# A change to a kernel

A Trainium2 kernel in Tile. Each change is traced through the code before it is run; then its result is given, and at the end why.

## The inputs

From the reference program:

~~~python
D_MODEL = 2048
BATCH = 1
SEQ = 256
DEPTH = 1
ATT_HEADS = 8
ATT_KV_HEADS = 2
HEAD_DIM = 128
IDX_HEADS = 8
IDX_DIM = 64
TOPK_MAX = 256
Q_BLOCK = 128
ROPE_THETA = 10000.0
ATT_SCALE = HEAD_DIM ** -0.5
IDX_SCALE = (IDX_HEADS * IDX_DIM) ** -0.5
HG_HEADS = 8
HG_KEY_DIM = 128
HG_VAL_DIM = 128
HG_CHUNK = 64
N_GROUPS = 4
EXPERTS_PER_GROUP = 8
N_EXPERTS = N_GROUPS * EXPERTS_PER_GROUP
EXPERT_FF = D_MODEL // 4
EPS = 1e-6
IN_SPLITS = (ATT_HEADS * HEAD_DIM, ATT_KV_HEADS * HEAD_DIM, ATT_KV_HEADS * HEAD_DIM,
             IDX_HEADS * IDX_DIM, IDX_DIM, IDX_HEADS,
             HG_HEADS * HG_KEY_DIM, HG_HEADS * HG_KEY_DIM, HG_HEADS * HG_VAL_DIM, HG_HEADS * HG_VAL_DIM,
             D_MODEL, D_MODEL)
IN_WIDTH = sum(IN_SPLITS)
kernel_name = 'hybrid_dsa_hgrn2_hmoe_block'
_first_inputs = setup_inputs
_narrow_inputs = setup_inputs
~~~

The reference program's inputs, by name, type and shape:

~~~text
x: float32 [1, 256, 2048]
c: float32 [1, 2048]
positions: int32 [1, 256]
w_ada: float32 [1, 2048, 12288]
b_ada: float32 [1, 12288]
g_norm1: float32 [1, 2048]
w_in: float32 [1, 2048, 10312]
g_head: float32 [1, 8, 128]
hg_lower_bounds: float32 [2, 1024]
w_attn_up: float32 [1, 1024, 2048]
w_hgrn_up: float32 [1, 1024, 2048]
w_out: float32 [1, 2048, 2048]
g_norm2: float32 [1, 2048]
w_router_group: float32 [1, 2048, 4]
b_router_group: float32 [1, 4]
w_router_expert: float32 [1, 2048, 32]
b_router_expert: float32 [1, 32]
w_exp_gate: float32 [1, 32, 2048, 512]
w_exp_up: float32 [1, 32, 2048, 512]
w_exp_down: float32 [1, 32, 512, 2048]
g_final: float32 [2048]
~~~

## The kernel

This version passes the check below. Parts that the changes do not touch are left out, as marked.

~~~python
from contextlib import ExitStack
import numpy as np
import concourse.bass as bass
from concourse import mybir
F32 = mybir.dt.float32
F32R = mybir.dt.float32r
I32 = mybir.dt.int32
AF = mybir.ActivationFunctionType
OP = mybir.AluOpType
AX = mybir.AxisListType
PSUM = bass.MemoryType.PSUM
D = 2048
S = 256
KT = D // 128
EPS = 1e-6
ATT_SCALE = 128 ** -0.5
IDX_SCALE = 512 ** -0.5
TOPK = 64
NEG = -1.0e30
LOWEST = -3.0e38
TAKEN = -3.3e38
C_HQ, C_HF, C_HI, C_HOG, C_GA, C_GH = 2120, 3144, 4168, 5192, 6216, 8264
N_EXP, CAP, FF = 32, 64, 512
FIRST_GROUPS = ((0, 2), (2, 2), (4, 4), (8, 4), (12, 4))
FIRST_DVE = (2, 3)
FIRST_HALVES = 1
FIRST_STEPS, PRODUCT_STEPS = 2, 1
ADA_SKIP = 6
ADA_MODES = "PPDDDDDDDDDDDDDD"
ADA_UNITS = []
for _b in range(0, 16, 2):
    _u = [(_b + i, q) for i in range(2) for q in range(4)]
    ADA_UNITS += _u if ADA_MODES[_b] == ADA_MODES[_b + 1] else sorted(_u, key=lambda x: x[1])
OUT_CHUNKS = tuple((512 * i, 512) for i in range(4))
GATE2_ROWS = ((), (), (0, 1), (2, 3))
FIRST_COLS = [(0, 512), (512, 512), (1024, 512), (1536, 292), (1828, 292), (2120, 512), (2632, 512),
              (C_HF, 512), (C_HI, 512), (C_HF + 512, 512), (C_HI + 512, 512)][:7 + 2 * FIRST_HALVES]
GATHERS = (2, 2) + (4,) * 7
DOWN_CHUNKS = OUT_CHUNKS
LAST_CHUNKS = DOWN_CHUNKS[:3] + ((1536, 256), (1792, 256))
R2, XG = 7, 22
def _two_pi():
    parts, rest = [], 2 * np.pi
    for _ in range(2):
        m, e = np.frexp(rest)
        p = float(np.ldexp(np.floor(m * 4096), e - 12))
        parts.append(p)
        rest -= p
    return parts + [float(np.float32(rest))]
TWO_PI = _two_pi()
K_ID, K_IOTA, K_KEEP = 0, 128, 192
K_U, K_V, K_SU, K_NC, K_INV, K_CH, K_N = 192, 320, 448, 576, 704, 800, 802
def constants():
    k = np.zeros((128, K_N), np.float32)
    i = np.arange(128)
    same = (i[:, None] // 64) == (i[None, :] // 64)
# ... lines 57 to 87 left out
PLACES = {}
# ... lines 89 to 92 left out
def packed(arrays):
    out = {n: np.empty(size, np.float32) for n, size in _end.items()}
    for (name, j, c, n), (_, off, shape) in PLACES.items():
        m = shape[1]
        w = arrays[name][0, 128 * j:128 * (j + m), c:c + n].reshape(m, 128, n)
        out[name][off:off + 128 * m * n] = w.transpose(1, 0, 2).reshape(-1)
    for name in ("w_exp_gate", "w_exp_up"):
        out[name] = np.ascontiguousarray(arrays[name][0].reshape(N_EXP, 4, 4, 128, FF).transpose(0, 1, 3, 2, 4))
    out["w_exp_down"] = np.ascontiguousarray(
        arrays["w_exp_down"][0].reshape(N_EXP, 4, 128, 4, 512).transpose(0, 3, 2, 1, 4))
    return out
class Block:
    def __init__(self, nc, tc, a):
        self.nc, self.tc, self.a = nc, tc, a
        with ExitStack() as ctx:
            self.ctx = ctx
            self.cst = ctx.enter_context(tc.tile_pool(name="cst", bufs=1))
            self.big = ctx.enter_context(tc.tile_pool(name="big", bufs=1))
            self.psum = ctx.enter_context(tc.tile_pool(name="ps", bufs=1, space=PSUM))
            self.n = 0
            self.sec = "a"
            with tc.tile_pool(name="dense", bufs=1, reuse_waits="tile") as self.dn:
# ... lines 115 to 120 left out
            with tc.tile_pool(name="moe", bufs=1, reuse_waits="tile") as self.moe:
                self.experts()
    def name(self, s):
        self.n += 1
        return f"{self.sec}_{s}{self.n}"
    def t8(self, shape, dt=F32):
        return self.big.tile(shape, dt, name=self.name("t8"), tag="t8", bufs=8)
    def t2(self, shape, dt=F32, tag="t2"):
        return self.dn.tile(shape, dt, name=self.name("t2"), tag=tag, bufs=25)
    def t1(self, shape, dt=F32):
        return self.dn.tile(shape, dt, name=self.name("t1"), tag="t1", bufs=6)
    def sm(self, shape, dt=F32):
        n = int(np.prod(shape[1:]))
        return self.dn.tile(shape, dt, name=self.name("sm"), tag="sm" if n <= 32 else "smm", bufs=40 if n <= 32 else 8)
    def keep(self, shape, dt=F32):
        return self.cst.tile(shape, dt, name=self.name("c"))
    def keepd(self, shape, dt=F32):
        return self.dn.tile(shape, dt, name=self.name("d"))
    def step(self, n=1):
        sec = self.sec
        for _ in range(n):
            while self.side:
                try:
                    next(self.side[0])
                    break
                except StopIteration:
                    self.side.pop(0)
        self.sec = sec
    def acc(self):
        return self.psum.tile([128, 512], F32, name=self.name("acc"), tag="acc", bufs=4)
    def misc(self):
        return self.psum.tile([128, 512], F32, name=self.name("ps"), tag="misc", bufs=3)
    def adabank(self):
        return self.psum.tile([128, 512], F32, name=self.name("ada"), tag="ada", bufs=1)
    def unit(self, key):
        array, off, shape = PLACES[key]
        t = self.big.tile(shape, F32, name=self.name("u"), tag="ring", bufs=4)
        n = int(np.prod(shape[1:]))
        self.nc.sync.dma_start(t.rearrange("p a b -> p (a b)"),
                               self.a[array][off:off + 128 * n].rearrange("(p n) -> p n", n=n))
        return t
    def rsqrt(self, v, n):
# ... lines 163 to 168 left out
        t, u = self.sm([128, 32]), self.sm([128, 32])
        for third in (True, False):
            nc.vector.tensor_mul(t[:, :n], y, v)
            nc.vector.tensor_mul(t[:, :n], t[:, :n], y)
            if third:
# ... lines 174 to 176 left out
                nc.vector.scalar_tensor_tensor(y, t[:, :n], 1.0, y, op0=OP.add, op1=OP.mult)
            else:
                nc.vector.tensor_scalar(t[:, :n], t[:, :n], -0.5, 1.5, op0=OP.mult, op1=OP.add)
                nc.vector.tensor_mul(y, y, t[:, :n])
        return y
    def mean_eps(self, ss, n):
        v = self.sm([128, 32])
        self.nc.vector.tensor_scalar(v[:, :ss.shape[-1]], ss, 1.0 / n, EPS, op0=OP.mult, op1=OP.add)
        return v[:, :ss.shape[-1]]
    def split_psum(self, ps, hi, lo, scale=1.0):
        nc = self.nc
        nc.scalar.activation(hi, ps, AF.Copy, scale=scale)
        if scale == 1.0:
            nc.vector.tensor_sub(lo, ps, hi.bitcast(F32))
        else:
            nc.vector.scalar_tensor_tensor(lo, ps, scale, hi.bitcast(F32), op0=OP.mult, op1=OP.subtract)
    def split_w(self, raw, n):
        nc = self.nc
        m = raw.shape[1]
        hi = self.dn.tile([128, m, n], F32R, name=self.name("wr"), tag="wr", bufs=3)
        lo = self.dn.tile([128, m, n], F32R, name=self.name("wl"), tag="wl", bufs=3)
        nc.scalar.activation(hi, raw, AF.Copy)
        nc.vector.tensor_sub(lo, raw, hi.bitcast(F32))
        return hi, lo
    def product(self, src, nk, c0, n, left, ps):
        nc = self.nc
        m = 1024 // n
        for u in range(nk // (2 * m)):
            raw = self.unit((src, 2 * m * u, c0, n))
            for q in range(2):
                hi, lo = self.split_w(raw[:, m * q:m * q + m, :], n)
                for jj in range(m):
                    j = m * (2 * u + q) + jj
# ... lines 210 to 214 left out
    def three(self, out, lr, ll, hi, lo, start, stop):
        mm = self.nc.tensor.matmul
        mm(out, lr, hi, start=start, stop=False)
        mm(out, lr, lo, start=False, stop=False)
        mm(out, ll, hi, start=False, stop=stop)
    def prepare(self):
# ... lines 221 to 225 left out
        crow = self.dn.tile([16, 128], F32, name="crow")
# ... lines 227 to 229 left out
        for t in range(2):
            x = self.t8([128, D])
            nc.sync.dma_start(x, a["x"][0, t * 128:(t + 1) * 128, :])
            self.xt.append(x)
        rows = self.dn.tile([128, 128], F32, name="rows")
# ... lines 235 to 238 left out
        grow = self.dn.tile([16, 128], F32, name="grow")
        q.dma_start(grow, a["g_final"].rearrange("(r f) -> r f", f=128))
        self.k, self.grow = k, grow
        self.ident = k[:, K_ID:K_ID + 128]
        self.U, self.V, self.SU, self.NC = [kd[:, i - K_KEEP:i - K_KEEP + 128] for i in (K_U, K_V, K_SU, K_NC)]
        self.inv = kd[:, K_INV - K_KEEP:K_INV - K_KEEP + 96]
# ... lines 245 to 251 left out
        ps = self.misc()
        nc.tensor.transpose(ps[:, :16], crow, self.ident[:16, :16])
        th = self.sm([128, 32])
        nc.scalar.activation(th[:, :16], ps[:, :16], AF.Tanh, scale=0.5)
        ca = self.keepd([128, 16])
        nc.vector.scalar_tensor_tensor(ca, th[:, :16], 1.0, ps[:, :16], op0=OP.add, op1=OP.mult)
# ... lines 258 to 267 left out
        ps = self.misc()
        nc.tensor.transpose(ps[:, :128], rows, self.ident)
        nc.vector.tensor_copy(cols, ps[:, :128])
        self.cols = cols
# ... lines 272 to 274 left out
    def first_norm(self):
        nc = self.nc
        self.yT = [self.t8([128, 8, 256]) for _ in range(2)]
        s1 = self.sm([128, 2])
        for t in range(2):
            ss = self.sm([128, 4])
            scr = self.misc()
            for c in range(4):
                nc.scalar.activation(scr, self.xt[t][:, c * 512:(c + 1) * 512], AF.Square, accum_out=ss[:, c:c + 1])
            nc.vector.tensor_reduce(s1[:, t:t + 1], ss, axis=AX.X, op=OP.add)
        r = self.rsqrt(self.mean_eps(s1, D), 2)
        for t in range(2):
            dg = self.t1([128, 128])
            nc.vector.tensor_scalar(dg, self.ident, r[:, t:t + 1], None, op0=OP.mult)
            for g in range(4):
# ... lines 290 to 314 left out
        ps = self.misc()
# ... lines 316 to 319 left out
        ps = self.misc()
# ... lines 321 to 323 left out
    def ada_columns(self, part, rhs):
        n, m = rhs.shape[-1], part.shape[-1] // 128
        ps = self.misc()
        for i in range(m):
            self.nc.tensor.matmul(ps[:, n * i:n * i + n], part[:, i * 128:(i + 1) * 128], rhs, start=True, stop=True)
        return ps[:, 0:m * n].rearrange("p (i r) -> p i r", r=n)
# ... lines 330 to 365 left out
    def gate_room(self, b):
        t = self.t2([128, 512])
        self.nc.gpsimd.memset(t, 0.0)
        c0 = (32 * 128, 80 * 128)[b // 12] + 512 * (b % 4)
        self.nc.gpsimd.dma_start(t[0:1, :], self.a["b_ada"][:, c0:c0 + 512])
        self.gates_in[b] = t
    def gate_rows(self, b, out):
        ps = self.misc()
        self.nc.tensor.matmul(ps, self.ones, self.gates_in[b], start=True, stop=True)
        self.nc.scalar.activation(out, ps, AF.Copy)
    def first_columns(self):
# ... lines 377 to 380 left out
        self.zi = [self.dn.tile([128, 584], F32, name=self.name("zi"), tag="zi", bufs=2) for _ in range(2)]
# ... lines 382 to 416 left out
        for g, (j0, nk) in enumerate(groups):
# ... lines 418 to 430 left out
            G = self.sm([128, nk, 2])
# ... lines 432 to 475 left out
    def forget(self, hh, z):
        nc = self.nc
        AB = []
# ... lines 479 to 484 left out
        A, B = AB
# ... lines 486 to 491 left out
    def left_h(self, j, t):
        s = slice(t * 128, (t + 1) * 128)
        return self.hr[j // 8][:, j % 8, s], self.hl[j // 8][:, j % 8, s]
# ... lines 495 to 534 left out
    def attention(self):
# ... lines 536 to 609 left out
        for t in range(2):
            nk = 128 * (t + 1)
            for g in range(2):
# ... lines 613 to 619 left out
                P = []
                for i2 in range(2):
# ... lines 622 to 628 left out
                    L = self.t2([128, 2, 256])
# ... lines 630 to 656 left out
    def dense_columns(self, c0):
        ps = [self.acc(), self.acc()]
        self.product("w_in", KT, c0, 512, self.left_h, ps)
        return ps
    def gate2(self, dst, ps, tmp):
        self.nc.scalar.activation(tmp, ps, AF.Tanh, scale=0.5)
        self.nc.vector.scalar_tensor_tensor(dst, tmp, 1.0, ps, op0=OP.add, op1=OP.mult)
    def middle_columns(self):
        self.sec = "hcol"
        nc, a = self.nc, self.a
        for hh in range(FIRST_HALVES, 2):
            self.forget(hh, self.dense_columns(C_HF + 512 * hh))
            ps = self.dense_columns(C_HI + 512 * hh)
            for t in range(2):
                v = self.t2([128, 512])
                nc.scalar.activation(v, ps[t], AF.Copy)
                self.v[t][hh] = v
        self.hog_columns()
# ... lines 675 to 677 left out
    def hog_columns(self):
        self.sec = "hog"
        nc, a = self.nc, self.a
        for hh in range(2):
            g = self.t2([128, 512])
            gh = a["g_head"].rearrange("o h v -> o (h v)")[:, hh * 512:(hh + 1) * 512]
            nc.gpsimd.dma_start(g, gh.to_broadcast([128, 512]))
            nc.vector.tensor_scalar(g, g, 0.5, None, op0=OP.mult)
            ps = self.dense_columns(C_HOG + 512 * hh)
# ... lines 687 to 691 left out
    def heads(self, x):
        return x.rearrange("p (h d) -> p h d", d=128)
    def hgrn(self):
# ... lines 695 to 699 left out
        for i in range(2):
            m = self.t2([128, 4, 128])
            nc.gpsimd.memset(m, 0.0)
            attm.append(m)
        self.yhT = [self.t8([128, 8, 256], F32R) for _ in range(2)]
        state = [None, None]
        late = []
        for hh in range(2):
            for t in range(2):
# ... lines 709 to 715 left out
                cum, rest, last = self.misc(), self.misc(), self.misc()
                mm(cum, self.U, lf, start=True, stop=True)
                mm(rest, self.V, lf, start=True, stop=True)
                for h in range(4):
                    mm(last[:, 2 * h:2 * h + 2], lf[:, h * 128:(h + 1) * 128], self.half, start=True, stop=True)
                qd, kd, ke = self.t2([128, 512]), self.t2([128, 512]), self.t2([128, 512])
                dec = self.sm([128, 4, 2])
                nc.scalar.activation(qd, cum, AF.Exp)
                nc.scalar.activation(kd, cum, AF.Exp, scale=-1.0)
                nc.scalar.activation(ke, rest, AF.Exp)
                nc.scalar.activation(dec, last[:, 0:8].rearrange("p (h c) -> p h c", c=2), AF.Exp)
# ... lines 727 to 731 left out
                T = []
                for src in (qd, kd):
                    ps = self.misc()
                    for h in range(4):
                        nc.tensor.transpose(ps[:, h * 128:(h + 1) * 128], src[:, h * 128:(h + 1) * 128], self.ident)
                    d = self.t2([128, 4, 128])
                    nc.scalar.activation(d, self.heads(ps), AF.Copy)
                    T.append(d)
                qdT, kdT = T
                ps = self.misc()
                for h in range(4):
                    mm(ps[:, h * 128:(h + 1) * 128], kdT[:, h, :], qdT[:, h, :], start=True, stop=True)
                am = attm[hh]
                nc.vector.copy_predicated(am, keepm[:, None, :].to_broadcast([128, 4, 128]), self.heads(ps))
                yield
                self.sec = "hgrn"
                o = self.misc()
                for h in range(4):
                    mm(o[:, h * 128:(h + 1) * 128], am[:, h, :], v[:, h * 128:(h + 1) * 128], start=h == 0,
                       stop=False, skip_group_check=True)
                for c in range(2):
                    rows = slice(64 * c, 64 * c + 64)
                    st = state[hh]
                    if st is not None:
                        for h in range(4):
                            mm(o[rows, h * 128:(h + 1) * 128], qdT[:, h, rows], st[:, h, :], start=False, stop=True,
                               skip_group_check=True)
                    if t == 1 and c == 1:
                        break
                    up = self.misc()
                    for h in range(4):
                        mm(up[:, h * 128:(h + 1) * 128], ke[rows, h * 128:(h + 1) * 128], v[rows, h * 128:(h + 1) * 128],
                           start=True, stop=True)
                    new = self.t2([128, 4, 128])
                    if st is None:
                        nc.vector.tensor_copy(new, self.heads(up))
                    else:
                        for h in range(4):
                            nc.vector.scalar_tensor_tensor(new[:, h, :], st[:, h, :], dec[:, h, c:c + 1],
# ... lines 771 to 774 left out
                on = self.t2([128, 4, 128])
                nc.scalar.activation(on, self.heads(o), AF.Copy)
                s2 = self.t1([128, 128])
                ss = self.sm([128, 4])
                for h in range(4):
                    nc.scalar.activation(s2, on[:, h, :], AF.Square, accum_out=ss[:, h:h + 1])
                r = self.rsqrt(self.mean_eps(ss, 128), 4)
                late.append((t, hh, on, r))
                yield
        for t, hh, on, r in late:
# ... lines 785 to 791 left out
            for h in range(4):
                nc.tensor.transpose(ps[:, h * 128:(h + 1) * 128], on[:, h, :], self.ident)
            s = slice(t * 128, (t + 1) * 128)
            self.split_psum(self.heads(ps), self.yhT[0][:, 4 * hh:4 * hh + 4, s], self.yhT[1][:, 4 * hh:4 * hh + 4, s])
            yield
    def spread(self, col, ps):
        nc = self.nc
        dg = self.t2([128, 512])
        for i in range(4):
            nc.vector.tensor_scalar(dg[:, i * 128:(i + 1) * 128], self.ident, col[:, i:i + 1], None, op0=OP.mult)
        nc.tensor.matmul(ps, self.ones, dg, start=True, stop=True)
    def gates(self):
        self.sec = "gate"
        self.sig = [[None] * 8 for _ in range(2)]
        for c in range(8):
            ps = self.dense_columns(C_GA + 512 * c)
            for t in range(2):
                g = self.t2([128, 512])
                self.nc.scalar.activation(g, ps[t], AF.Tanh, scale=0.5)
                self.sig[t][c] = g
    def left_of(self, pair):
        def left(j, t):
            s = slice(t * 128, (t + 1) * 128)
            return pair[0][:, j, s], pair[1][:, j, s]
        return left
    def left_m(self, j, t):
        s = slice(t * 128, (t + 1) * 128)
        return self.mT[j // 8][0][:, j % 8, s], self.mT[j // 8][1][:, j % 8, s]
    def merge(self):
        self.sec = "up"
        nc, a = self.nc, self.a
        self.sec = "up"
        self.mT = [[self.t8([128, 8, 256], F32R) for _ in range(2)] for _ in range(2)]
        for c in range(4):
            for k, (w, left) in enumerate((("w_attn_up", self.yaT), ("w_hgrn_up", self.yhT))):
# ... lines 827 to 831 left out
            for t in range(2):
# ... lines 833 to 835 left out
                for i in range(4):
                    nc.tensor.transpose(ps[:, i * 128:(i + 1) * 128], m[:, i * 128:(i + 1) * 128], self.ident)
                s = slice(t * 128, (t + 1) * 128)
                g, j = c // 2, 4 * (c % 2)
                self.split_psum(self.heads(ps), self.mT[g][0][:, j:j + 4, s], self.mT[g][1][:, j:j + 4, s], scale=0.5)
    def router_weights(self):
        nc, a = self.nc, self.a
        q = nc.sync
        wr = self.keepd([128, KT, 36])
        q.dma_start(wr[:, :, 0:4], a["w_router_group"][0].rearrange("(j p) e -> p j e", p=128))
        q.dma_start(wr[:, :, 4:36], a["w_router_expert"][0].rearrange("(j p) e -> p j e", p=128))
        br = self.keepd([128, 36])
        q.dma_start(br[:, 0:4], a["b_router_group"].to_broadcast([128, 4]))
        q.dma_start(br[:, 4:36], a["b_router_expert"].to_broadcast([128, 32]))
        self.wr, self.br = wr, br
        self.rev = self.keepd([128, 8])
        nc.vector.tensor_scalar(self.rev, self.k[:, K_IOTA:K_IOTA + 8], -1.0, 8.0, op0=OP.mult, op1=OP.add)
    def router_bias(self):
        nc = self.nc
        sh2, G2 = self.mod["sh2"], self.mod["sc2"]
        nc.vector.tensor_mul(G2, G2, self.cols[:, 112:128])
        tr = self.sm([128, 36])
        nc.vector.tensor_scalar(tr, self.wr[:, 0, :], sh2[:, 0:1], None, op0=OP.mult)
        for j in range(1, KT):
            nc.vector.scalar_tensor_tensor(tr, self.wr[:, j, :], sh2[:, j:j + 1], tr, op0=OP.mult, op1=OP.add)
        ps = self.misc()
        nc.tensor.matmul(ps[:, 0:36], self.ones, tr, start=True, stop=True)
        nc.vector.tensor_add(self.br, self.br, ps[:, 0:36])
        nc.vector.tensor_mul(self.wr, self.wr, G2[:, :, None].to_broadcast([128, KT, 36]))
    def project(self):
        self.sec = "out"
        nc, a = self.nc, self.a
        self.router_bias()
        self.x2 = [self.t8([128, D]) for _ in range(2)]
        self.gt2 = self.t8([128, D])
        chunks = OUT_CHUNKS
        ss = [self.sm([128, len(chunks)]) for _ in range(2)]
        rt = self.misc()
        for c, (c0, n) in enumerate(chunks):
            s = slice(c0, c0 + n)
            if c0 % 512 == 0:
                gt = self.t2([128, 512])
# ... lines 878 to 880 left out
            for i in GATE2_ROWS[c]:
                self.gate_rows(12 + i, self.gt2[:, 512 * i:512 * i + 512])
            x2 = []
            for t in range(2):
                x = self.t2([128, n])
                nc.gpsimd.dma_start(x, a["x"][0, t * 128:(t + 1) * 128, s])
                x2.append(self.x2[t][:, s])
                nc.vector.tensor_mul(x2[t], ps[t][:, :n], gt[:, c0 % 512:c0 % 512 + n])
                nc.vector.tensor_add(x2[t], x2[t], x)
                scr = self.t2([128, n])
                nc.scalar.activation(scr, x2[t], AF.Square, accum_out=ss[t][:, c:c + 1])
            for t in range(2):
                tp = self.misc()
                for i in range(n // 128):
                    nc.tensor.transpose(tp[:, i * 128:(i + 1) * 128], x2[t][:, i * 128:(i + 1) * 128], self.ident)
                xT = self.t2([128, n])
                if t:
                    nc.vector.tensor_copy(xT, tp[:, :n])
                else:
                    nc.scalar.activation(xT, tp[:, :n], AF.Copy)
                for i in range(n // 128):
                    nc.tensor.matmul(rt[:, 64 * t:64 * t + 36], xT[:, i * 128:(i + 1) * 128], self.wr[:, c0 // 128 + i, :],
                                     start=c == 0 and i == 0 and t == 0, stop=c == len(chunks) - 1 and i == n // 128 - 1,
                                     skip_group_check=True)
        rstd = self.keep([128, 2])
        v = self.sm([128, 2])
        for t in range(2):
            nc.vector.tensor_reduce(v[:, t:t + 1], ss[t], axis=AX.X, op=OP.add)
        r = self.rsqrt(self.mean_eps(v, D), 2)
        nc.vector.tensor_copy(rstd, r)
        self.rstd = rstd
        assert self.ada_i == 64
        self.route(rt)
    def route(self, rt):
        self.sec = "route"
        nc = self.nc
        V = nc.vector
        T = lambda n, m: self.sm([128, n, m])
        g, e = T(2, 4), T(8, 8)
        for t in range(2):
            for out, c0, n in ((e[:, 4 * t:4 * t + 4, :].rearrange("p g e -> p (g e)"), 4, 32), (g[:, t, :], 0, 4)):
                V.scalar_tensor_tensor(out, rt[:, 64 * t + c0:64 * t + c0 + n], self.rstd[:, t:t + 1], self.br[:, c0:c0 + n],
                                       op0=OP.mult, op1=OP.add)
        def first(v, r, n):
            mx, eq, m = T(r, 1), T(r, n), T(r, 1)
            V.tensor_reduce(mx, v, axis=AX.X, op=OP.max)
            V.tensor_tensor(eq, v, mx.to_broadcast([128, r, n]), op=OP.is_equal)
            V.tensor_mul(eq, eq, self.rev[:, None, 0:n].to_broadcast([128, r, n]))
            V.tensor_reduce(m, eq, axis=AX.X, op=OP.max)
            V.tensor_tensor(eq, eq, m.to_broadcast([128, r, n]), op=OP.is_equal)
            return mx, eq
        m1, o1 = first(e, 8, 8)
        gmax, og = first(g, 2, 4)
        e2 = T(8, 8)
        V.scalar_tensor_tensor(e2, o1, LOWEST, e, op0=OP.mult, op1=OP.add)
        eg = T(2, 4)
        V.tensor_sub(eg, g, gmax.to_broadcast([128, 2, 4]))
        nc.scalar.activation(eg, eg, AF.Exp)
        m2, o2 = first(e2, 8, 8)
        pg = T(2, 1)
        V.tensor_reduce(pg, eg, axis=AX.X, op=OP.add)
# ... lines 942 to 944 left out
        comb8 = self.comb.rearrange("p t (g e) -> p (t g) e", e=8)
        og1 = og.rearrange("p t g -> p (t g)")[:, :, None].to_broadcast([128, 8, 8])
        V.tensor_add(sel8, o1, o2)
        V.tensor_mul(sel8, sel8, og1)
# ... lines 949 to 952 left out
        V.tensor_scalar(den, ex, 1.0, None, op0=OP.add)
        d24 = den.rearrange("p (t g) o -> p t (g o)", t=2)
        V.tensor_mul(d24, d24, pg.to_broadcast([128, 2, 4]))
        V.reciprocal(den, den)
        V.tensor_mul(d24, d24, og)
        V.tensor_mul(comb8, o2, ex.to_broadcast([128, 8, 8]))
        V.tensor_add(comb8, comb8, o1)
        V.tensor_mul(comb8, comb8, den.to_broadcast([128, 8, 8]))
        pos = self.misc()
        su = self.SU
        nc.tensor.matmul(pos[:, 0:32], su, sel[:, 0, :], start=True, stop=True)
        nc.tensor.matmul(pos[:, 32:64], su, sel[:, 1, :], start=False, stop=False, skip_group_check=True)
        nc.tensor.matmul(pos[:, 32:64], self.ones, sel[:, 0, :], start=False, stop=True, skip_group_check=True)
        self.pos = self.keep([128, 2, 32])
        V.scalar_tensor_tensor(self.pos, pos[:, 0:64].rearrange("p (t e) -> p t e", t=2), 1.0, sel, op0=OP.add, op1=OP.mult)
        V.tensor_scalar(self.pos, self.pos, -1.0, None, op0=OP.add)
        self.over = self.keep([128, 2, 32])
        V.tensor_scalar(self.over, self.pos, float(CAP) - 0.5, None, op0=OP.is_gt)
        cnt = self.sm([128, 1])
        V.tensor_reduce(cnt, self.over.rearrange("p t e -> p (t e)"), axis=AX.X, op=OP.add)
        V.tensor_mul(self.over, self.over, self.comb)
        ps = self.misc()
        nc.tensor.matmul(ps[:, 0:1], self.ones, cnt, start=True, stop=True)
        self.flag = self.keep([128, 1], I32)
        V.tensor_copy(self.flag, ps[:, 0:1])
    def room(self, shape):
        tag, pool = self.ring_order[self.ring_i % len(self.ring_order)]
        self.ring_i += 1
        bufs = {"ring": 4, "t8": 8, "ring2": R2}[tag]
        return pool.tile(shape, F32, name=self.name("u"), tag=tag, bufs=bufs)
    def slot(self, src, shape):
        t = self.room(shape)
        if shape[2] == 512:
            self.nc.sync.dma_start(t.rearrange("p j f -> p (j f)"), src.rearrange("p j f -> p (j f)"))
        else:
            self.nc.sync.dma_start(t, src)
        return t
    def mt(self, shape, tag, bufs):
        return self.moe.tile(shape, F32, name=self.name(tag), tag=tag, bufs=bufs)
    def experts(self):
        self.sec = "moe"
        nc, a = self.nc, self.a
        V = nc.vector
        mm = nc.tensor.matmul
        self.ring_i = 0
        self.ring_order = [("ring", self.big)] * 4 + [("t8", self.big)] * 3 + [("ring2", self.moe)] * R2
        self.z = [self.t8([128, D]) for _ in range(2)]
        gt2 = self.gt2
        iota = self.k[:, K_IOTA:K_IOTA + CAP]
        wg, wu, wd = a["w_exp_gate"], a["w_exp_up"], a["w_exp_down"]
        waiting = None
        for g4, ge in enumerate(GATHERS):
            first = sum(GATHERS[:g4])
            P = []
            for t in range(2):
                p = self.mt([128, ge, CAP], "P", 4)
                for i in range(ge):
                    e = first + i
                    V.tensor_scalar(p[:, i, :], iota, self.pos[:, t, e:e + 1], self.rstd[:, t:t + 1], op0=OP.is_equal, op1=OP.mult)
                P.append(p.rearrange("p e s -> p (e s)"))
            xg = []
            if g4:
                self.gather(P, xg, KT)
            for pr in range(ge // 2):
                e0 = first + 2 * pr
                gT = []
                for i in range(2):
                    e = e0 + i
                    sl = slice((2 * pr + i) * CAP, (2 * pr + i + 1) * CAP)
                    gu = self.acc()
                    for u in range(4):
                        wgu = [self.slot(w[e, u], [128, 4, FF]) for w in (wg, wu)]
                        self.gather(P, xg, 4 * u + 4)
                        for jj in range(4):
                            j = 4 * u + jj
                            for k in range(2):
                                mm(gu[64 * k:64 * k + 64, :], xg[j][:, sl], wgu[k][:, jj, :], start=j == 0, stop=j == KT - 1,
                                   skip_group_check=True)
                    gs = self.mt([128, FF], "gu", 2)
                    V.tensor_copy(gs, gu)
                    ps = self.misc()
                    for f in range(4):
                        nc.tensor.transpose(ps[:, f * 128:(f + 1) * 128], gs[:, f * 128:(f + 1) * 128], self.ident)
                    v = ps.rearrange("p (f s) -> p f s", f=4)
                    si = self.mt([128, 4, CAP], "si", 2)
                    nc.scalar.activation(si, v[:, :, 0:CAP], AF.Silu)
                    h = self.mt([128, 4, CAP], "hT", 4)
                    V.tensor_mul(h, si, v[:, :, CAP:2 * CAP])
                    gT.append(h)
                ps = self.misc()
                for t in range(2):
                    p = self.mt([128, 2, CAP], "Pc", 4)
                    for i in range(2):
                        V.tensor_scalar(p[:, i, :], iota, self.pos[:, t, e0 + i:e0 + i + 1], self.comb[:, t, e0 + i:e0 + i + 1],
                                        op0=OP.is_equal, op1=OP.mult)
                    nc.tensor.transpose(ps[:, t * 128:(t + 1) * 128], p.rearrange("p e s -> p (e s)"), self.ident)
                sc = self.mt([128, 256], "S", 2)
                nc.scalar.activation(sc, ps[:, 0:256], AF.Copy)
                if e0 == N_EXP - 2:
                    self.prepare_finish()
                last = e0 == N_EXP - 2
                for c0, n in LAST_CHUNKS if last else DOWN_CHUNKS:
                    s = slice(c0, c0 + n)
                    wdd = [self.slot(wd[e0 + i, c0 // 512, :, :, c0 % 512:c0 % 512 + n], [128, 4, n]) for i in range(2)]
                    yp = self.acc()
                    for f in range(4):
                        for i in range(2):
                            mm(yp[64 * i:64 * i + 64, :n], gT[i][:, f, :], wdd[i][:, f, :], start=f == 0, stop=f == 3,
                               skip_group_check=True)
                    ys = self.mt([128, n], "ys", 4)
                    V.tensor_mul(ys, yp[:, :n], gt2[:, s])
                    if waiting:
                        self.scatter(*waiting)
                    waiting = (sc, ys, c0, n, e0)
                if last:
                    self.scatter(*waiting)
        self.overflow(wg, wu, wd, gt2)
        self.finish()
    def overflow(self, wg, wu, wd, gt2):
        nc, tc = self.nc, self.tc
        V = nc.vector
        mm = nc.tensor.matmul
        n = nc.values_load(self.flag[0:1, 0:1], min_val=0, max_val=2 * S)
        with tc.If(n > 0):
            P = []
            for t in range(2):
                p = self.mt([128, 2, 128], "P", 4)
                V.memset(p, 0.0)
                V.tensor_scalar(p[:, t, :], self.ident, self.rstd[:, t:t + 1], None, op0=OP.mult)
                P.append(p.rearrange("p e s -> p (e s)"))
            self.ring_i, self.ring_order = 0, [("ring", self.big)] * 2
            room = [self.room([128, 8, 256]) for _ in range(2)]
            self.ring_i, self.ring_order = 0, [("ring2", self.moe)] * R2
            xg = self.gather(P, [], KT, [room[j // 8][:, j % 8, :] for j in range(KT)])
            with tc.For_i(0, N_EXP, 1) as e:
                pg = [self.acc(), self.acc()]
                pu = [self.acc(), self.acc()]
                one = bass.ds(e, 1)
                for u in range(4):
                    wgu = [self.slot(w[one, u].rearrange("o p j f -> p (o j) f"), [128, 4, FF]) for w in (wg, wu)]
                    for jj in range(4):
                        j = 4 * u + jj
                        for t in range(2):
                            for k, ps in ((0, pg), (1, pu)):
                                mm(ps[t], xg[j][:, t * 128:(t + 1) * 128], wgu[k][:, jj, :], start=j == 0, stop=j == KT - 1)
                hT = []
                for t in range(2):
                    h = self.mt([128, FF], "ys", 4)
                    nc.scalar.activation(h, pg[t], AF.Silu)
                    V.tensor_mul(h, h, pu[t])
                    ps = self.misc()
                    for f in range(4):
                        nc.tensor.transpose(ps[:, f * 128:(f + 1) * 128], h[:, f * 128:(f + 1) * 128], self.ident)
                    x = self.mt([128, FF], "gu", 2)
                    V.tensor_copy(x, ps)
                    hT.append(x)
                for c in range(4):
                    s = slice(512 * c, 512 * c + 512)
                    w = self.slot(wd[one, c].rearrange("o p j d -> p (o j) d"), [128, 4, 512])
                    for t in range(2):
                        ps = self.misc()
                        for f in range(4):
                            mm(ps, hT[t][:, f * 128:(f + 1) * 128], w[:, f, :], start=f == 0, stop=f == 3)
                        y = self.mt([128, 512], "ys", 4)
                        V.tensor_mul(y, ps, gt2[:, s])
                        z = self.z[t][:, s]
                        V.scalar_tensor_tensor(z, y, self.over[:, t, one], z, op0=OP.mult, op1=OP.add)
            for c0, n in LAST_CHUNKS:
                self.scale_columns(c0, n)
    def gather(self, P, xg, upto, room=None):
        nc = self.nc
        n = P[0].shape[-1]
        while len(xg) < upto:
            j = len(xg)
            ps = self.misc()
            for t in range(2):
                nc.tensor.matmul(ps[:, 0:n], self.x2[t][:, j * 128:(j + 1) * 128], P[t], start=t == 0, stop=t == 1)
            x = room[j] if room else self.mt([128, n], "xg", XG)
            nc.scalar.activation(x, ps[:, 0:n], AF.Identity, scale=self.mod["sc2"][:, j:j + 1], bias=self.mod["sh2"][:, j:j + 1])
            xg.append(x)
        return xg
    def scatter(self, sc, ys, c0, n, e0):
        s = slice(c0, c0 + n)
        for t in range(2):
            ps = self.misc()
            self.nc.tensor.matmul(ps[:, :n], sc[:, t * 128:(t + 1) * 128], ys, start=True, stop=True)
            self.nc.vector.tensor_add(self.z[t][:, s], (self.z if e0 else self.x2)[t][:, s], ps[:, :n])
        if e0 == N_EXP - 2:
            self.scale_columns(c0, n)
    def rows_of(self, col):
        dg = self.mt([128, 512], "ys", 4)
        for i in range(4):
            self.nc.vector.tensor_scalar(dg[:, i * 128:(i + 1) * 128], self.ident, col[:, i:i + 1], None, op0=OP.mult)
        ps = self.acc()
        self.nc.tensor.matmul(ps, self.ones, dg, start=True, stop=True)
        return ps
    def prepare_finish(self):
        nc = self.nc
        self.zg = [self.t8([128, D]) for _ in range(2)]
        self.ring_i, self.ring_order = 0, [("ring", self.big)] * 4 + [("ring2", self.moe)] * R2
        self.ss = [self.mt([128, len(LAST_CHUNKS)], "ss", 2) for _ in range(2)]
        self.gf = []
        for c in range(4):
            ps = self.rows_of(self.gfin[:, 4 * c:4 * c + 4])
            for i in range(2):
                x = self.mt([128, 256], "xg", XG)
                nc.scalar.activation(x, ps[:, 256 * i:256 * i + 256], AF.Copy)
                self.gf.append(x)
    def scale_columns(self, c0, n):
        nc = self.nc
        c = [c for c, _ in LAST_CHUNKS].index(c0)
        for t in range(2):
            scr = self.mt([128, n], "ys", 4)
            nc.scalar.activation(scr, self.z[t][:, c0:c0 + n], AF.Square, accum_out=self.ss[t][:, c:c + 1])
        for t in range(2):
            for b in range(c0, c0 + n, 256):
                nc.vector.tensor_mul(self.zg[t][:, b:b + 256], self.z[t][:, b:b + 256], self.gf[b // 256])
    def finish(self):
        self.sec = "fin"
        nc, a = self.nc, self.a
        V = nc.vector
        v = self.mt([128, 2], "s2", 2)
        for t in range(2):
            V.tensor_reduce(v[:, t:t + 1], self.ss[t], axis=AX.X, op=OP.add)
        self.sm = lambda shape, dt=F32: self.moe.tile(shape, dt, name=self.name("sm"), tag="sm", bufs=8)
        r = self.rsqrt(self.mean_eps(v, D), 2)
        for c in range(4):
            s = slice(512 * c, 512 * c + 512)
            nc.scalar.activation(self.zg[0][:, s], self.zg[0][:, s], AF.Copy, scale=r[:, 0:1])
            V.tensor_scalar(self.zg[1][:, s], self.zg[1][:, s], r[:, 1:2], None, op0=OP.mult)
            for t in range(2):
                nc.sync.dma_start(a["out"][0, t * 128:(t + 1) * 128, s], self.zg[t][:, s])
def body(nc, tc, a):
    Block(nc, tc, a)
_INS = ["x", "c", "positions", "w_ada", "b_ada", "g_norm1", "w_in", "g_head", "hg_lower_bounds", "w_attn_up", "w_hgrn_up",
        "w_out", "g_norm2", "w_router_group", "b_router_group", "w_router_expert", "b_router_expert",
        "w_exp_gate", "w_exp_up", "w_exp_down", "g_final"]
def kernel(**inputs):
    import concourse.bacc as bacc
    import concourse.tile as tile
    from concourse.bass_utils import run_bass_kernel_spmd
    nc = bacc.Bacc("TRN2", target_bir_lowering=False, num_devices=1)
# ... lines 1195 to 1197 left out
    a = {n: nc.dram_tensor(n, v.shape, mybir.dt.from_np(v.dtype), kind="ExternalInput").ap() for n, v in arrays.items()}
    a["out"] = nc.dram_tensor("out", (1, S, D), F32, kind="ExternalOutput").ap()
    with tile.TileContext(nc) as tc:
        body(nc, tc, a)
    r = run_bass_kernel_spmd(nc, [arrays], core_ids=[0])
    return r.results[0]["out"]
~~~

## The check

Each version is built for the chip and then run in the instruction-level simulator with its race detector on. The run must end, and the outputs must be finite and agree with the reference within bounds. A version can fail by a data race, a semaphore race, a deadlock, NaN or inf, wrong values, a read of memory that it has not written, or a refusal by the build. The simulator fills memory that was never written with NaN and refuses most reads of bytes that still belong to an earlier tile. Tile gives a tile its slot at its first write; tiles of one tag take their slots in the order in which the code first writes them, while other ready work may be reordered; a deadlock over slots is found when the kernel is built. The race detector takes semaphore waits and drains, with what follows from them, as order. Queue order serves between TensorE's matmuls and transposes, except in the row-tile case below; on another engine it does not order a compute instruction's write after an earlier compute instruction's read, whatever the distance. It also counts as data races, when nothing orders them, two engines on one PSUM bank and 32-partition quadrant, reads included; two matmuls from different row tiles of one tiling mode into one bank and quadrant; and two Pool instructions in which different Q7 cores both read or both write the same 16 partitions, the cores being counted from each operand's start partition. A wait on an engine's compute instruction covers its earlier compute instructions. Most reads of SBUF or PSUM bytes last written under another tensor's name are refused, padding included.

## Change 1, to the kernel above

~~~diff
--- before.py
+++ after.py
@@ -38,7 +38,7 @@
 GATHERS = (2, 2) + (4,) * 7
 DOWN_CHUNKS = OUT_CHUNKS
 LAST_CHUNKS = DOWN_CHUNKS[:3] + ((1536, 256), (1792, 256))
-R2, XG = 7, 22
+R2, XG = 7, 18
 def _two_pi():
     parts, rest = [], 2 * np.pi
     for _ in range(2):
@@ -910,6 +910,11 @@
         nc.vector.tensor_copy(rstd, r)
         self.rstd = rstd
         assert self.ada_i == 64
+        self.xs = [[self.t8([128, D], F32R) for _ in range(2)] for _ in range(2)]
+        for c in range(4):
+            for t in range(2):
+                s = slice(512 * c, 512 * c + 512)
+                nc.scalar.activation(self.xs[t][0][:, s], self.x2[t][:, s], AF.Copy, scale=rstd[:, t:t + 1])
         self.route(rt)
     def route(self, rt):
         self.sec = "route"
@@ -975,6 +980,11 @@
         nc.tensor.matmul(ps[:, 0:1], self.ones, cnt, start=True, stop=True)
         self.flag = self.keep([128, 1], I32)
         V.tensor_copy(self.flag, ps[:, 0:1])
+        for c in range(4):
+            for t in range(2):
+                s = slice(512 * c, 512 * c + 512)
+                V.scalar_tensor_tensor(self.xs[t][1][:, s], self.x2[t][:, s], self.rstd[:, t:t + 1],
+                                       self.xs[t][0][:, s].bitcast(F32), op0=OP.mult, op1=OP.subtract)
     def room(self, shape):
         tag, pool = self.ring_order[self.ring_i % len(self.ring_order)]
         self.ring_i += 1
@@ -987,16 +997,16 @@
         else:
             self.nc.sync.dma_start(t, src)
         return t
-    def mt(self, shape, tag, bufs):
-        return self.moe.tile(shape, F32, name=self.name(tag), tag=tag, bufs=bufs)
+    def mt(self, shape, tag, bufs, dt=F32):
+        return self.moe.tile(shape, dt, name=self.name(tag), tag=tag, bufs=bufs)
     def experts(self):
         self.sec = "moe"
         nc, a = self.nc, self.a
         V = nc.vector
         mm = nc.tensor.matmul
         self.ring_i = 0
-        self.ring_order = [("ring", self.big)] * 4 + [("t8", self.big)] * 3 + [("ring2", self.moe)] * R2
-        self.z = [self.t8([128, D]) for _ in range(2)]
+        self.ring_order = [("ring", self.big)] * 4 + [("t8", self.big)] * 1 + [("ring2", self.moe)] * R2
+        self.z = self.x2
         gt2 = self.gt2
         iota = self.k[:, K_IOTA:K_IOTA + CAP]
         wg, wu, wd = a["w_exp_gate"], a["w_exp_up"], a["w_exp_down"]
@@ -1005,10 +1015,10 @@
             first = sum(GATHERS[:g4])
             P = []
             for t in range(2):
-                p = self.mt([128, ge, CAP], "P", 4)
+                p = self.mt([128, ge, CAP], "P", 4, F32R)
                 for i in range(ge):
                     e = first + i
-                    V.tensor_scalar(p[:, i, :], iota, self.pos[:, t, e:e + 1], self.rstd[:, t:t + 1], op0=OP.is_equal, op1=OP.mult)
+                    V.tensor_scalar(p[:, i, :], iota, self.pos[:, t, e:e + 1], None, op0=OP.is_equal)
                 P.append(p.rearrange("p e s -> p (e s)"))
             xg = []
             if g4:
@@ -1046,8 +1056,11 @@
                         V.tensor_scalar(p[:, i, :], iota, self.pos[:, t, e0 + i:e0 + i + 1], self.comb[:, t, e0 + i:e0 + i + 1],
                                         op0=OP.is_equal, op1=OP.mult)
                     nc.tensor.transpose(ps[:, t * 128:(t + 1) * 128], p.rearrange("p e s -> p (e s)"), self.ident)
-                sc = self.mt([128, 256], "S", 2)
-                nc.scalar.activation(sc, ps[:, 0:256], AF.Copy)
+                sc = self.mt([128, 256], "S", 2, F32R)
+                V.tensor_scalar(sc, ps[:, 0:256], 0.0, None, op0=OP.is_gt)
+                scr = self.mt([128, 256], "Sw", 2)
+                cw = self.mt([128, 1], "cw", 2)
+                nc.scalar.activation(scr, ps[:, 0:256], AF.Copy, accum_out=cw)
                 if e0 == N_EXP - 2:
                     self.prepare_finish()
                 last = e0 == N_EXP - 2
@@ -1059,8 +1072,11 @@
                         for i in range(2):
                             mm(yp[64 * i:64 * i + 64, :n], gT[i][:, f, :], wdd[i][:, f, :], start=f == 0, stop=f == 3,
                                skip_group_check=True)
-                    ys = self.mt([128, n], "ys", 4)
-                    V.tensor_mul(ys, yp[:, :n], gt2[:, s])
+                    raw = self.mt([128, n], "ys", 2)
+                    V.scalar_tensor_tensor(raw, yp[:, :n], cw, gt2[:, s], op0=OP.mult, op1=OP.mult)
+                    ys = [self.mt([128, n], "yp", 4, F32R) for _ in range(2)]
+                    nc.scalar.activation(ys[0], raw, AF.Copy)
+                    V.tensor_sub(ys[1], raw, ys[0].bitcast(F32))
                     if waiting:
                         self.scatter(*waiting)
                     waiting = (sc, ys, c0, n, e0)
@@ -1076,9 +1092,9 @@
         with tc.If(n > 0):
             P = []
             for t in range(2):
-                p = self.mt([128, 2, 128], "P", 4)
-                V.memset(p, 0.0)
-                V.tensor_scalar(p[:, t, :], self.ident, self.rstd[:, t:t + 1], None, op0=OP.mult)
+                p = self.mt([128, 2, 128], "P", 4, F32R)
+                V.tensor_scalar(p, self.ident[:, None, :].to_broadcast([128, 2, 128]), 0.0, None, op0=OP.mult)
+                V.tensor_copy(p[:, t, :], self.ident)
                 P.append(p.rearrange("p e s -> p (e s)"))
             self.ring_i, self.ring_order = 0, [("ring", self.big)] * 2
             room = [self.room([128, 8, 256]) for _ in range(2)]
@@ -1097,7 +1113,7 @@
                                 mm(ps[t], xg[j][:, t * 128:(t + 1) * 128], wgu[k][:, jj, :], start=j == 0, stop=j == KT - 1)
                 hT = []
                 for t in range(2):
-                    h = self.mt([128, FF], "ys", 4)
+                    h = self.mt([128, FF], "ys", 2)
                     nc.scalar.activation(h, pg[t], AF.Silu)
                     V.tensor_mul(h, h, pu[t])
                     ps = self.misc()
@@ -1113,7 +1129,7 @@
                         ps = self.misc()
                         for f in range(4):
                             mm(ps, hT[t][:, f * 128:(f + 1) * 128], w[:, f, :], start=f == 0, stop=f == 3)
-                        y = self.mt([128, 512], "ys", 4)
+                        y = self.mt([128, 512], "ys", 2)
                         V.tensor_mul(y, ps, gt2[:, s])
                         z = self.z[t][:, s]
                         V.scalar_tensor_tensor(z, y, self.over[:, t, one], z, op0=OP.mult, op1=OP.add)
@@ -1126,7 +1142,9 @@
             j = len(xg)
             ps = self.misc()
             for t in range(2):
-                nc.tensor.matmul(ps[:, 0:n], self.x2[t][:, j * 128:(j + 1) * 128], P[t], start=t == 0, stop=t == 1)
+                for i in range(2):
+                    nc.tensor.matmul(ps[:, 0:n], self.xs[t][i][:, j * 128:(j + 1) * 128], P[t], start=t == 0 and i == 0,
+                                     stop=t == 1 and i == 1)
             x = room[j] if room else self.mt([128, n], "xg", XG)
             nc.scalar.activation(x, ps[:, 0:n], AF.Identity, scale=self.mod["sc2"][:, j:j + 1], bias=self.mod["sh2"][:, j:j + 1])
             xg.append(x)
@@ -1135,12 +1153,13 @@
         s = slice(c0, c0 + n)
         for t in range(2):
             ps = self.misc()
-            self.nc.tensor.matmul(ps[:, :n], sc[:, t * 128:(t + 1) * 128], ys, start=True, stop=True)
-            self.nc.vector.tensor_add(self.z[t][:, s], (self.z if e0 else self.x2)[t][:, s], ps[:, :n])
+            for i in range(2):
+                self.nc.tensor.matmul(ps[:, :n], sc[:, t * 128:(t + 1) * 128], ys[i], start=i == 0, stop=i == 1)
+            self.nc.vector.tensor_add(self.z[t][:, s], self.z[t][:, s], ps[:, :n])
         if e0 == N_EXP - 2:
             self.scale_columns(c0, n)
     def rows_of(self, col):
-        dg = self.mt([128, 512], "ys", 4)
+        dg = self.mt([128, 512], "ys", 2)
         for i in range(4):
             self.nc.vector.tensor_scalar(dg[:, i * 128:(i + 1) * 128], self.ident, col[:, i:i + 1], None, op0=OP.mult)
         ps = self.acc()
@@ -1148,8 +1167,8 @@
         return ps
     def prepare_finish(self):
         nc = self.nc
-        self.zg = [self.t8([128, D]) for _ in range(2)]
-        self.ring_i, self.ring_order = 0, [("ring", self.big)] * 4 + [("ring2", self.moe)] * R2
+        self.zg = [self.big.tile([128, D], F32, name=self.name("zg"), tag="ring", bufs=4) for _ in range(2)]
+        self.ring_i, self.ring_order = 0, [("ring", self.big)] * 2 + [("ring2", self.moe)] * R2
         self.ss = [self.mt([128, len(LAST_CHUNKS)], "ss", 2) for _ in range(2)]
         self.gf = []
         for c in range(4):
@@ -1162,7 +1181,7 @@
         nc = self.nc
         c = [c for c, _ in LAST_CHUNKS].index(c0)
         for t in range(2):
-            scr = self.mt([128, n], "ys", 4)
+            scr = self.mt([128, n], "ys", 2)
             nc.scalar.activation(scr, self.z[t][:, c0:c0 + n], AF.Square, accum_out=self.ss[t][:, c:c + 1])
         for t in range(2):
             for b in range(c0, c0 + n, 256):
~~~

### Trace

1. The diff, hunk by hunk.
 - `XG` 22→18.
 - `project`: four `t8` tiles `xs` in F32R; ScalarE writes the hi halves `xs[t][0]`.
 - `route` end: VectorE writes the lo halves `xs[t][1]`.
 - `mt` gains `dt`.
 - `experts`: the ring order keeps one `t8` room; `z` becomes `x2` itself.
 - `P` becomes F32R zeros and ones without `rstd`.
 - `sc` becomes `ps > 0` in F32R; new tags `Sw` and `cw`.
 - `raw` in `ys` (2 buffers); a hi/lo pair in `yp` (4 buffers).
 - `overflow`: `P` zeroed by a multiply; `ys` has 2 buffers.
 - `gather`: four matmuls per `j`. `scatter`: two per `t`, with `z` updated in place.
 - `rows_of` and `scale_columns`: `ys` 2.
 - `prepare_finish`: `zg` moves to tag `ring`.

2. Does `t8` (8 slots) hold? In `project`, `mT` has 4, `x2` 2 and `gt2` 1, which is 7. `xs` is first written after `rstd`, which depends on all of `x2` and so on the last matmuls that read `mT`; those four slots come free. Then `x2` 2 + `gt2` 1 + `xs` 4 = 7, leaving one for `("t8", self.big)] * 1`. Before, `x2` 2, `z` 2, `gt2` 1 and three rooms also made 8, so no other tile was alive there. First-write order is `xs` hi, `xs` lo, then the room. No cycle.

3. SBUF in bytes per partition. `big`: ring 32768 + t8 65536 = 98304. `moe`: ring2 57344, P 4096, xg 18432, gu 4096, si 2048, hT 4096, Pc 2048, S 2048, Sw 2048, cw 64, ys 4096, yp 8192, ss and s2 128, sm 1024, together 109760. The sum is 208064. The Trainium skill gives 224 KiB less 16 KiB scratch, about 208 KiB, so about 4,800 are left for `cst`. Its visible members are `k` (192 columns kept, by the `K_KEEP` offset: 768), ones 512, `pos`, `over` and `comb` 768, small tiles of about 300, and perhaps `cols` 512, under 3 KiB. Parts of `prepare` are left out, so this sum is not complete, but the growth is only 2112 bytes and the visible members leave room.

4. `xg` at 18: a group holds 16. The next group's first two take the free slots, and its third waits for an earlier group's tile, whose last reads are earlier matmuls on the queue. At `prepare_finish` all gate/up matmuls of expert 31 are already written, so the eight `gf` tiles wait only on earlier work. `overflow` passes `room` and takes no `xg`.

5. `ring` with `zg`. Rooms in the last pair: chunk 0 ring, ring; chunk 1 ring2 0,1; chunk 2 ring2 2,3; chunk 3 ring2 4,5; chunk 4 ring2 6 and ring. `zg` is first written in `scale_columns` during chunk 1, after chunk 0's scatter. Ring first writes are therefore w0a, w0b, zg0, zg1, w4b. The last takes a slot that chunk 0 freed. Slots come from a free pool, so held `zg` tiles do not block. In `overflow` `[("ring", self.big)] * 2` asks two rooms: `zg` 2 + 2 = 4. It fits exactly.

6. `yp`: chunk 0 writes 2; chunk 1 writes 2 more, then scatters chunk 0; chunk 2 takes chunk 0's slots. Four suffice, across pair boundaries too. `S` at 2: the waiting chunk keeps the previous pair's `sc` while the new one is written. `ys` at 2 holds only `raw`, `scr`, `dg`, `h` and `y`, each last used before the next but one is needed. `cw` has its last read at the pair's fourth (or fifth) chunk.

7. Values. `gather` now sums `(hi+lo)` of `x2*rstd` against 0/1, which equals the old `x2` times `rstd` in `P`. An empty slot gives `sh2` only. In `scatter`, each slot row of the transposed `Pc` holds at most one token across both halves, so `accum_out=cw` sums to that token's weight, and `sc` marks its place. An empty slot has `cw` 0. Unselected pairs have `pos` −1 and match no iota. A selected second expert's weight involves an exponential, positive unless it underflows, where its share is nil as well. The result is `sc * (yp*cw*gt2)`, as before.

8. Is `x2` damaged by `z = self.x2`? Gathers, those of `overflow` included, read `xs`. The lo halves read `x2` in `route`, before any scatter in code order, and Tile orders that write-after-read. The first scatter adds onto `x2`, which is just what `self.x2` in `e0 == 0` gave.

9. Operands. F32R outputs from `activation`, `tensor_sub`, `scalar_tensor_tensor` and now `tensor_scalar` feed F32R matmuls on both sides, so no F32 partner is mixed in; `ys[0].bitcast(F32)` reads the same tensor. `scalar_tensor_tensor(raw, yp, cw, gt2)` has one PSUM input and a [128,1] pointer. `AF.Copy` with a pointer scale is used in `finish` already. ScalarE's accumulator output is the sum of the results whatever the function, per the Trainium skill's activation-table page. In `overflow`, ident times 0.0 is finite, so `p` is written whole, then `p[:, t, :]` gets the identity.

10. PSUM: does VectorE's `tensor_scalar(sc, ps...)` collide with ScalarE's `activation(scr, ps...)`? Both read one bank with no data link between them, and the skill says that even two reads collide. Both go through one Tile tensor, and Tile serializes any same-bank pair from two engines. The accumulation groups in `gather` (start only at t=0,i=0; stop at t=1,i=1) and `scatter` (i=0 start, i=1 stop) each own a `misc` tile and are not interleaved within it.

11. Weighing. No slot cycle appears, every new name is written before it is read, and the algebra agrees. The split keeps hi and lo on both matmul sides that are not 0/1, so precision should hold. The riskiest new access is `zg` sharing `ring` with the overflow rooms, closed by `[("ring", self.big)] * 2`. What remains is the tight space sum and a builder check not visible here. The forecast is a pass.

Verdict before the run: it passes the check (chance of passing: 82 in 100).

### Result

The version passed the check. It also gave the right result on a Trainium2 chip.

## Why change 1 passed

A near version deadlocked:

~~~text
DeadlockException: Deadlock detected!
Tile moe_t82665_11529 (needed by I-11636, InstTensorTensor from kernel.py::1188) is waiting for a slot of tag 't8' of pool 'big' (bufs=8); all of that tag's slots are held by moe_t82664_11528, out_t81184_5782, out_t81185_5783, out_t81186_5784, out_t81340_6590, out_t81341_6591, out_t81342_6592, out_t81343_6593.
If the tiles on a line above must be live at the same time, raise bufs= for their tag or give some of them another tag.
  line 1219, in kernel: with tile.TileContext(nc) as tc:
~~~

From that version to this one:

~~~diff
--- before.py
+++ after.py
@@ -1168,6 +1168,6 @@
     def prepare_finish(self):
         nc = self.nc
-        self.zg = [self.t8([128, D]) for _ in range(2)]
-        self.ring_i, self.ring_order = 0, [("ring", self.big)] * 4 + [("ring2", self.moe)] * R2
+        self.zg = [self.big.tile([128, D], F32, name=self.name("zg"), tag="ring", bufs=4) for _ in range(2)]
+        self.ring_i, self.ring_order = 0, [("ring", self.big)] * 2 + [("ring2", self.moe)] * R2
         self.ss = [self.mt([128, len(LAST_CHUNKS)], "ss", 2) for _ in range(2)]
         self.gf = []
~~~

The place most easily broken is tag `t8`, with eight slots. After this change seven belong to tiles that live into the expert phase: two of `self.x2` (now also `self.z`), `self.gt2` and four of `self.xs`. `overflow` still gathers from `xs`, multiplies by `gt2` and updates `self.z`, so none of the seven is released before it.

The near version kept `self.zg = [self.t8([128, D]) for _ in range(2)]`. Seven plus two is nine. Its message lists exactly that: `out_t81184_5782` and `out_t81185_5783` (likely `x2`), `out_t81186_5784` (likely `gt2`), four from `out_t81340_6590` to `out_t81343_6593` (likely `xs`), and `moe_t82664_11528`, likely the first `zg`. The second waits at an InstTensorTensor, likely the multiply in `scale_columns`. `finish` reads both `zg` tiles, so the first cannot go.

The passing line gives `zg` `tag="ring", bufs=4`. During the last down chunks the ring rooms are only passing weights, and `[("ring", self.big)] * 2` in `overflow` asks for two more: two plus two is four. `t8` then needs seven plus one weight room. The rule, that tiles live together must fit their tag's slots, comes from the message.

The trace in hindsight. The forecast was right. Steps 2 and 5 decided it together: step 2 counts seven long-lived `t8` tiles plus one room, and step 5 counts two `zg` tiles and two rooms in `ring`. Neither says that the old `t8` placement would need nine slots, which is what the near version ran into. The recount of step 3 agrees: 98304 + 109760 = 208064, leaving about 4,800, with growth of 2112. That step rested on left-out lines of `prepare` for the rest of `cst`; the pass settles that the space suffices and that the builder takes the new F32R operands. The chip run gave the right result, so the doubt about values is settled for these inputs.

To carry over. When a change adds long-lived tiles to a tag, count every tile of that tag still live at the last phase, including ones first written late, and check that tiles moved to another tag fit beside its remaining users.
